# A change to a kernel

A Trainium2 kernel in raw Bass. Each change is traced through the code before it is run; then its result is given, and at the end why.

## The inputs

From the reference program:

~~~python
D_MODEL = 1024
BATCH = 1
SEQ = 512
DEPTH = 1
CHUNK = 64
MEM_LEN = 256
EPS = 1e-6
NEG = -1e30
FOX_HEAD_DIM = 64
D_FOX = 3 * D_MODEL // 4
FOX_HEADS = D_FOX // FOX_HEAD_DIM
Q_BLOCK = 128
D_S5 = 3 * D_MODEL // 4
S5_GROUP = 16
S5_GROUPS = D_S5 // S5_GROUP
S5_STATE = 64
D_MEM = D_MODEL // 2
MEM_HEADS = 4
MEM_HEAD_DIM = D_MEM // MEM_HEADS
N_BRANCH = 3
IN_SIZES = (D_FOX, D_FOX, D_FOX, FOX_HEADS, D_FOX,
            D_S5, D_S5,
            D_MEM, D_MEM,
            N_BRANCH * D_MODEL)
N_IN = sum(IN_SIZES)
DEPTH_2 = 2
HEAD_DIM = 64
A_Q_HEADS = 8
A_KV_HEADS = 2
B_GROUPS = ((128, 1), (512, 4), (2048, 16))
B_HEADS = 4
N_B = len(B_GROUPS)
D_FF = 4 * D_MODEL
GRID_W = 64
ROPE_THETA = 10000.0
A_Q_W = A_Q_HEADS * HEAD_DIM
A_KV_W = A_KV_HEADS * HEAD_DIM
B_W = B_HEADS * HEAD_DIM
IN_SIZES_2 = [A_Q_W, A_KV_W, A_KV_W] + [B_W] * (3 * N_B) + [D_MODEL, D_MODEL]
IN_W = sum(IN_SIZES_2)
IN_SPLITS = [int(v) for v in np.cumsum(IN_SIZES_2)[:-1]]
def setup_inputs(seed=0):
    out = dict(first_inputs(seed))
    for name, value in second_inputs(seed + 1).items():
        if name != "x":
            out[name + "_2"] = value
    return out
def setup_inputs(seed=0):
    import zlib
    import numpy as np
    out = dict(_drawn_inputs(seed))
    spreads = {}
    factors = {'g_norm': 8.0,
     'g_mem_norm': 8.0,
     'g_final': 2.84,
     'b_merge': 8.0,
     'lam_re': 64.0,
     'lam_im': 64.0,
     'log_step': 64.0,
     's5_b_re': 64.0,
     's5_b_im': 64.0,
     's5_c_re': 64.0,
     's5_c_im': 64.0,
     'b_glu': 8.0,
     'g_mix_2': 5.105,
     'q_norm_a_2': 8.0,
     'k_norm_a_2': 8.0,
     'q_norm_b_2': 8.0,
     'k_norm_b_2': 8.0}
    for name, (base, spread) in spreads.items():
        noise = np.random.default_rng([zlib.crc32(name.encode()), seed]).standard_normal(out[name].shape)
        drawn = base * np.exp(spread * noise) if base else spread * noise
        out[name] = __import__('jax').numpy.asarray(drawn.astype(out[name].dtype))
    for name, factor in factors.items():
        out[name] = (out[name] * factor).astype(out[name].dtype)
    return out
~~~

## The kernel

This version passes the check below. Parts that the changes do not touch are left out, as marked.

~~~python
import math
import numpy as np
import concourse.bass as bass
from concourse import mybir
F32 = mybir.dt.float32
F32R = mybir.dt.float32r
I32 = mybir.dt.int32
ALU = mybir.AluOpType
ACT = mybir.ActivationFunctionType
AX_X = mybir.AxisListType.X
P = 128
SEQ = 512
TT = SEQ // P
D = 1024
KD = D // P
# ... lines 16 to 30 left out
LAYERS = 2
A_H, HD, B_H = 8, 64, 4
# ... lines 33 to 44 left out
        self.sem = sem
        self.total = 0
class Stage:
    def __init__(self, K, entry, tensor_entry):
        self.K = K
        self.entry = {e: entry for e in K.seen}
# ... lines 51 to 58 left out
        def _(e):
            for sem, value in self.entry[name].values():
                if self.K.seen[name].get(sem.name, 0) < value:
                    self.K.seen[name][sem.name] = value
                    e.wait_ge(sem, value)
            f(e)
# ... lines 65 to 80 left out
        self.last = {}
        self.seen = {e: {} for e in ("sync", "tensor", "vector", "scalar")}
        self.rms_count = 0
# ... lines 84 to 86 left out
    def sig(self, name):
        if name not in self.signals:
            self.signals[name] = Signal(self.nc.alloc_semaphore(name))
        return self.signals[name]
    def link(self, engine, name, ins):
        s = self.sig(name)
        s.total += 1
        ins.then_inc(s.sem, 1)
        engine.wait_ge(s.sem, s.total)
    def stage(self, entry=None, tensor_entry=None):
        return Stage(self, dict(self.last if entry is None else entry), tensor_entry)
    def close(self, **last):
        for engine, signal in last.items():
            self.last[engine] = (signal.sem, signal.total)
# ... lines 101 to 117 left out
        split = [j for j in range(i, len(self.slabs)) if self.slabs[j][3]]
# ... lines 119 to 121 left out
    def weight_here(self, engine, key):
        if key[1] is None:
            self.slab_here(engine, key[0])
        else:
            engine.wait_ge(self.sig("half_split").sem, self.half_of[key[0]] + min(key[1] + 1, 2))
# ... lines 127 to 133 left out
    for i, (src, _, _, _) in enumerate(K.slabs):
        for turn in K.sync_turns.get(i, ()):
# ... lines 136 to 151 left out
    for i, (_, _, w, split) in enumerate(K.slabs):
# ... lines 153 to 170 left out
    K.first = {}
    def add(name, w, rows, col0, cols, split=True, part=None, pairs=False, width=SLAB_W):
# ... lines 173 to 191 left out
    K.ada_after = {}
    K.ada_slab = {}
# ... lines 194 to 199 left out
        last = len(K.slabs) - 1
        key = (last, 1) if K.slabs[last][3] else (last, None)
        K.ada_after[key] = len(K.slabs)
        K.ada_slab[len(K.slabs)] = (l, i)
        K.done[len(K.slabs)] = (K.sig("ada_scaled").sem, l * 24 + i + 1)
# ... lines 205 to 226 left out
        for b, (pw, rows) in enumerate((("w_proj_fox", 768), ("w_proj_s5", 768), ("w_proj_mem", 512))):
# ... lines 228 to 257 left out
        ins = K.nc.scalar.activation(w[:, k, :], w[:, k, :], ACT.Copy, scale=K.c_act[:, k:k + 1])
# ... lines 259 to 267 left out
def ada_sum(K, pe, slab):
# ... lines 269 to 273 left out
    for c in range(2):
        ins = K.nc.tensor.matmul(K.ps[:, 7, 2 * (n % 2) + c:2 * (n % 2) + c + 1], K.ada_acc[:, n % 2, c * P:(c + 1) * P],
                                 K.ones[:, 0:1], start=True, stop=True)
    ins.then_inc(K.sig("ada_summed").sem, 1)
def ada_take(K, e, slab):
    l, i = K.ada_slab[slab]
    n = l * 24 + i
# ... lines 281 to 287 stand in the diff
    after = after or {}
    N = len(tiles)
    final = {}
    for n, t in enumerate(tiles):
        for m in t:
            if m[5] is not None:
                final[m[5]] = n
                K.weight_used(m[5], made.sem, m0 + n + 1)
    ada = {}
    for key, n in final.items():
        if key in K.ada_after:
            ada.setdefault(max(n - 2, 0), []).append(K.ada_after[key])
    if ada and dve is None:
        raise ValueError("ada's slabs belong to stages in which VectorE takes the tiles")
    bufs = (7 if ada else 8) // banks
    both = act is not None and dve is not None
    on = [n for n in range(N) if act_on is None or act_on(n)]
    acted = lambda n: sum(1 for x in on if x <= n)
    def view(n):
        b = (n % bufs) * banks
        return ps[:, b:b + banks, :]
    with K.stage(entry, arriving[2] if arriving else tensor_entry) as block:
# ... lines 310 to 342 stand in the diff
            @block.scalar
            def _(e):
                j = 0
                for n in range(N):
                    if not both or n in on:
                        e.wait_ge(made.sem, m0 + n + 1)
                        if both and j >= act_lead:
                            e.wait_ge(taken.sem, t0 + on[j - act_lead] + 1)
                        act(e, n, view(n)).then_inc((between if both else taken).sem, 1)
                        j += 1
                    for s in ada.get(n, []):
                        ada_scale(K, e, s)
        if dve is not None:
            @block.vector
            def _(e):
                for n in range(N):
                    e.wait_ge(made.sem, m0 + n + 1)
                    if both:
                        e.wait_ge(between.sem, b0 + acted(n))
                    dve(e, n, view(n)).then_inc(taken.sem, 1)
                    for s in ada.get(n - 2, []):
                        ada_take(K, e, s)
                    for s in ada.get(n, []):
                        ada_add(K, e, s)
                for s in ada.get(N - 2, []) + ada.get(N - 1, []):
                    ada_take(K, e, s)
# ... lines 369 to 372 left out
        K.close(scalar=between)
    n_ada = sum(len(x) for x in ada.values())
    K.sig("ada_taken").total += n_ada
    K.close(tensor=made, vector=taken)
    if n_ada:
        K.close(ada=K.sig("ada_taken"))
class Stream:
    def __init__(self, K, tiles, banks, take, arriving=None, also=None):
        self.K, self.tiles, self.banks, self.take_one = K, tiles, banks, take
        self.arriving, self.also = arriving, also
        self.made, self.taken = K.sig("stream_made"), K.sig("stream_taken")
        self.m0, self.t0 = self.made.total, self.taken.total
        self.fed = self.took = 0
        self.seen = set()
        self.size = len(tiles[0])
        for n, t in enumerate(tiles):
            for m in t:
                K.weight_used(m[5], self.made.sem, self.m0 + n + 1)
        self.made.total += len(tiles)
        self.taken.total += len(tiles)
    def feed(self, pe, upto):
# ... lines 394 to 402 stand in the diff
                    pe.wait_ge(self.taken.sem, self.t0 + before[-1] + 1)
            if key not in self.seen:
                self.seen.add(key)
                K.weight_here(pe, key)
            out = K.ps[0:rows, self.banks[n], cols[0]:cols[1]]
            ins = K.nc.tensor.matmul(out, lhsT, rhs, start=start, stop=stop)
            if stop:
                ins.then_inc(self.made.sem, 1)
# ... lines 411 to 421 left out
def column_tiles(K, slab0, n_tiles, kt, rhs, n=SEQ, bank=0):
    out = []
    for m in range(n_tiles):
        s = slab0
        for _ in range(m // 2):
            s = K.next_slab(s)
        c = (m % 2) * P
        if K.slabs[s][3]:
            hi, lo = K.half(s, m % 2)
            rh, rl = rhs
# ... lines 432 to 438 left out
def token_tiles(K, slab, x):
    hi, lo = K.whole(slab)
    xh, xl = x
    out = []
    for t in range(TT):
        pairs = [p for k in range(KD) for p in ((xh[:, k, t * P:(t + 1) * P], hi[:, k, :]),
                                                (xl[:, k, t * P:(t + 1) * P], hi[:, k, :]),
# ... lines 446 to 457 stand in the diff
    rt = K.region(f"root{K.rms_count}", [P, 2, SEQ], 53248)
    tmp = K.region(f"normed{K.rms_count}", [P, 2, SEQ], 57344)
    root_, rstd = rt[:, 0, 0:n], rt[:, 1, 0:n]
    pair = isinstance(dst, tuple)
    ready, used, root, scaled, high, low = (K.sig(s) for s in (
# ... lines 463 to 490 stand in the diff
        @block.vector
# ... lines 492 to 504 stand in the diff
                if k >= 2 and pair:
                    e.wait_ge(low.sem, l0 + k - 1)
                out = tmp[:, k % 2, 0:n] if pair else dst[:, k, 0:n]
                v.scalar_tensor_tensor(out, src[:, k, 0:n], gain[:, k:k + 1], rstd,
                                       ALU.mult, ALU.mult).then_inc(scaled.sem, 1)
                if pair and k >= 1:
# ... lines 511 to 518 stand in the diff
    before = dict(K.last)
    K.close(scalar=root, vector=scaled)
    if pair:
# ... lines 522 to 527 stand in the diff
    names = ("scores_made", "max_made", "exp_made", "sum_inverted", "probs_made", "probs_turned", "turned_copied",
             "values_made", "values_copied")
    S, M, X, I, Q, T, C, V, N = (K.sig(s) for s in names)
    s0, mm0, x0, i0, q0, t0, c0, v0, n0 = (g.total for g in (S, M, X, I, Q, T, C, V, N))
    U = len(steps)
    wide = max(st["width"] for st in steps) > 512
# ... lines 534 to 597 left out
                            ins = nc.tensor.matmul(s_view(i, u, w)[:, w - P:w], K.ident_half, st["diagonal"],
                                                   start=False, stop=True)
# ... lines 600 to 711 left out
        def turn(pool):
            for i in range(U):
                normalised(pool, i)
# ... lines 715 to 721 left out
    K.close(tensor=V, scalar=C, vector=N)
def exact_exp(K, e, out, x, t, n, p):
    v = K.nc.vector
    step = lambda ins: K.link(e, "dve_step", ins)
# ... lines 726 to 739 left out
    step = lambda ins: K.link(e, "dve_step", ins)
# ... lines 741 to 746 left out
    nc, R = K.nc, K.region
# ... lines 748 to 777 left out
    tmp = R("rotated", [P, G6, NC5], 46720)
# ... lines 779 to 796 left out
    K.fox = dict(qA=qA, kA=kA, vS=vS, forget=forget, causal=causal)
    bb1, bb2 = B1, B2
    ps = K.ps
    loaded, ready, turned, acted = (K.sig(s) for s in ("s5_loaded", "s5_ready", "s5_turned", "s5_acted"))
    spread = K.sig("log_step_spread")
    with K.stage() as block:
        @block.scalar
        def _(e):
            e.dma_start(lamn[:, 0, 0:P5], T["lam_re"][0]).then_inc(loaded.sem, 16)
            e.dma_start(lamn[:, 0, P5:P], T["lam_re"][0]).then_inc(loaded.sem, 16)
            e.dma_start(lamn[:, 1, 0:P5], T["lam_im"][0]).then_inc(loaded.sem, 16)
            e.dma_start(lamn[:, 1, P5:P], T["lam_im"][0]).then_inc(loaded.sem, 16)
            e.dma_start(lscol[:, :], T["log_step"].rearrange("l g -> g l")).then_inc(loaded.sem, 16)
            e.dma_start(B1[0:P5, :, :], T["s5_b_re"][0].rearrange("g p h -> p g h")).then_inc(loaded.sem, 16)
            e.dma_start(B1[P5:P, :, :], T["s5_b_im"][0].rearrange("g p h -> p g h")).then_inc(loaded.sem, 16)
            e.dma_start(crow[:, :, 0:P5], T["s5_c_re"][0].rearrange("(t g) h p -> (g h) t p", t=6)
                        ).then_inc(loaded.sem, 16)
            e.dma_start(crow[:, :, P5:P], T["s5_c_im"][0].rearrange("(t g) h p -> (g h) t p", t=6)
                        ).then_inc(loaded.sem, 16)
    arriving = rms_stage(K, K.xT, SEQ, K.g_norm, K.hT)
    tiles = []
# ... lines 818 to 827 left out
    sq, sk, sv = K.scratch_q, K.scratch_k, K.scratch_v.rearrange("(t p) n -> p t n", p=P)
# ... lines 829 to 849 left out
        rows = staged[:, slot:slot + 2, :].rearrange("p a n -> p (a n)")
# ... lines 851 to 918 left out
        rows = K.scratch_f.rearrange("(o h) n -> o (h n)", o=1).broadcast_to([P, FOX_H * SEQ])
# ... lines 920 to 927 left out
    before = dict(K.last)
# ... lines 929 to 1226 left out
    K.close(vector=d_done, tensor=stream.made, scalar=gelu)
    arriving = (gelu, 0, {}, 1)
    tiles = []
# ... lines 1230 to 1238 left out
        K.link(e, "dve_step", v.scalar_tensor_tensor(th[n % 2], th[n % 2], 1.0, yP[:, n, :], ALU.add, ALU.mult))
# ... lines 1240 to 1242 left out
    tiles_stage(K, tiles, 1, act=glu_act, dve=glu_dve, arriving=arriving, act_lead=2)
    K.close(loads=qb)
# ... lines 1245 to 1247 left out
    nc, R = K.nc, K.region
    v = nc.vector
    xn = R("xn", [P, TT, D], 0)
    rows = R("rows", [P, 2, P], 24576)
# ... lines 1252 to 1254 left out
    at = {}
    r = 0
    for name, n in vec:
        at[name] = r
# ... lines 1259 to 1262 left out
        def _(sp):
            sp.dma_start(K.const[:, :], T["const_main"]).then_inc(ld.sem, 16)
            sp.dma_start(xn[:, :, :], T["x"][0].rearrange("(t p) d -> p t d", p=P)).then_inc(ld.sem, 16)
            for name, n in vec:
                a = T[name]
                a = a.rearrange("l (r n) -> (l r) n", n=P) if len(a.shape) == 2 else a.rearrange("(r n) -> r n", n=P)
                sp.dma_start(rows[at[name]:at[name] + n, 0, :], a).then_inc(ld.sem, 16)
            sp.dma_start(rows[0:96, 1, :], T["b_ada_2"].rearrange("l (r n) -> (l r) n", n=P)).then_inc(ld.sem, 16)
            sp.dma_start(K.b_forget[:, :], T["b_forget"].rearrange("l h -> h l")).then_inc(ld.sem, 16)
        @block.vector
        def _(e):
            v.memset(K.eps[:, :], EPS).then_inc(K.sig("eps_set").sem, 1)
    ld.total += 16 * (4 + len(vec))
    K.sig("eps_set").total += 1
    K.close(loads=ld, vector=K.sig("eps_set"))
    tiles = [[(0, P, 0, rows[0:n_rows, 0, :], None, None, True, True),
              (0, P, P, rows[0:96, 1, :], None, None, True, True)]]
# ... lines 1280 to 1285 left out
    tiles_stage(K, tiles, 1, dve=take)
    col = lambda name, n, off=0: K.cols[:, 0, at[name] + off:at[name] + off + n]
    K.g_norm, K.g_mem_norm, K.g_final = col("g_norm", 8), col("g_mem_norm", 8), col("g_final", 8)
    K.s5_d = col("s5_d", 6)
    K.g_mix = [col("g_mix_2", 8, 8 * l) for l in range(LAYERS)]
    K.g_mlp = [col("g_mlp_2", 8, 8 * l) for l in range(LAYERS)]
    K.c_col = col("c_2", 8)
    K.b_ada = [K.cols[:, 1, 48 * l:48 * l + 48] for l in range(LAYERS)]
# ... lines 1294 to 1296 left out
        def _(e):
            v.tensor_scalar(K.half_b_glu[:, :], col("b_glu", 6), 0.5, None, ALU.mult)
            v.tensor_scalar(K.half_b_merge[:, :], col("b_merge", 24), 0.5, None, ALU.mult).then_inc(ha.sem, 1)
        @block.scalar
        def _(e):
            nc.scalar.activation(K.c_act[:, :], K.c_col, ACT.Silu).then_inc(si.sem, 1)
    ha.total += 1
    si.total += 1
    K.close(vector=ha, scalar=si)
def fox_stages(K, T, away):
    nc, R = K.nc, K.region
# ... lines 1308 to 1311 left out
    K.ident_half = ident_half[:, :]
    K.sig("x_back").total += 16
    K.close(store=away, x_back=K.sig("x_back"))
# ... lines 1315 to 1317 left out
        def _(e):
            v.tensor_copy(causal_half[:, :], causal[:, :])
            v.tensor_copy(ident_half[:, :], K.ident).then_inc(halves.sem, 1)
    halves.total += 1
    K.close(halves=halves)
    probs = R("fox_probs", [P, 3, 2, SEQ], 61440)
    turned = R("fox_turned", [P, 2, 2, SEQ], 87552)
# ... lines 1325 to 1346 left out
        t0, t1 = tmp[:, n % 4, 0, :], tmp[:, n % 4, 1, :]
        K.link(e, "dve_step", v.scalar_tensor_tensor(t1, t0, 1.0, ps[:, 0, :], ALU.add, ALU.mult))
        return v.scalar_tensor_tensor(y[:, n, :], y[:, n, :], 0.5, t1, ALU.mult, ALU.mult)
    tiles_stage(K, column_tiles(K, K.first[slab], n_tiles, KD, K.hT), 1, act=act, dve=dve)
def mem_stages(K, T):
    nc, R = K.nc, K.region
# ... lines 1353 to 1357 left out
    tiles = column_tiles(K, K.first["mk"], 4, KD, memT, n=MEM)
# ... lines 1359 to 1372 left out
    tiles_stage(K, tiles, 1, dve=dve)
    probs = R("mem_probs", [P, 3, 2, MEM], 40960)
    turned = R("mem_turned", [P, 2, 2, MEM], 49152)
# ... lines 1376 to 1389 left out
    tiles = []
    for mp in range(n_pairs):
        for b, (src, kt) in enumerate(branches):
# ... lines 1393 to 1409 left out
        t0, t1 = tmp[:, n % 4, 0, :], tmp[:, n % 4, 1, :]
        if b == 0:
            return v.scalar_tensor_tensor(merged[:, m, :], t0, 1.0, ps[:, 1, :], ALU.add, ALU.mult)
        K.link(e, "dve_step", v.scalar_tensor_tensor(t1, t0, 1.0, ps[:, 1, :], ALU.add, ALU.mult))
# ... lines 1414 to 1417 left out
        K.link(e, "dve_step", v.tensor_copy(parts[0][:, m, :], merged[:, m, :]))
        return v.tensor_tensor(parts[1][:, m, :], merged[:, m, :], parts[0][:, m, :].bitcast(F32), ALU.subtract)
    tiles_stage(K, merge_tiles(K, branches, 4, names), 2, act=act, dve=dve)
def block_one(K, T):
# ... lines 1422 to 1431 left out
        def _(e):
            e.dma_start(away, K.y_s5[:, :, :]).then_inc(sv.sem, 16)
            e.dma_start(K.xT[:, :, :], K.scratch_x.rearrange("(t p) n -> p t n", p=P)).then_inc(K.sig("x_back").sem, 16)
# ... lines 1435 to 1440 left out
        def _(e):
            e.dma_start(memn[:, :, :], T["mem"][0].rearrange("(t p) d -> p t d", p=P)).then_inc(ml.sem, 16)
            e.dma_start(K.y_s5[:, :, :], away).then_inc(sr.sem, 16)
# ... lines 1444 to 1453 left out
    K.close(back=sr)
    merged = R("merged", [P, KD, SEQ], 0)
    tmp = R("merge_tmp", [P, 4, 2, SEQ], 16384)
# ... lines 1457 to 1473 stand in the diff
    v = nc.vector
    TC = R(f"TC{l}", [P, 8, TT, HD], 4096)
    TS = R(f"TS{l}", [P, 8, TT, HD], 4096 + 8192)
    tok = R(f"tok{l}", [P, 9, TT, SLAB_W], 22528)
# ... lines 1478 to 1482 left out
    rl, td = K.sig("rope_loaded"), K.sig("rope_tables")
    r0 = rl.total
    before = dict(K.last)
    with K.stage() as block:
        @block.vector
        def _(e):
            e.wait_ge(rl.sem, r0 + 16 * 9)
            for i in range(8):
# ... lines 1491 to 1495 left out
                for lo in range(0, HD, 2 * half):
                    for x, y in ((lo, lo + half), (lo + half, lo)):
                        gs = gn[:, i, y:y + half].unsqueeze(1).broadcast_to([P, TT, half])
                        ins = v.scalar_tensor_tensor(TS[:, i, :, x:x + half], rope[:, a + 1, :, x:x + half], sc, gs,
# ... lines 1500 to 1504 left out
    first = K.first[f"qkv{l}"]
# ... lines 1506 to 1513 left out
    for i in range(12):
        K.weight_used((first + i, 2), MA.sem, b["qkv_made"] + i + 1)
    with K.stage(before, arriving[2]) as block:
        @block.tensor
        def _(pe):
            for i in range(12):
                if i >= 4:
                    if n_before(i - 3):
                        pe.wait_ge(SC.sem, b["qkv_scaled"] + n_before(i - 3))
                    vt = v_before(i - 3) + (1 if i - 4 >= 2 else 0)
# ... lines 1524 to 1535 stand in the diff
        @block.scalar
        def _(e):
            for i in range(12):
# ... lines 1539 to 1593 left out
def turn_stage(K, turn, stream, paces):
    nc, ps = K.nc, K.ps
    made, acted, taken = (K.sig(s) for s in ("turn_made", "turn_acted", "turn_taken"))
    m0, a0, t0 = made.total, acted.total, taken.total
# ... lines 1598 to 1600 left out
    with K.stage(tensor_entry={}) as block:
# ... lines 1602 to 1618 left out
        def _(e):
            e.wait_ge(K.sig("x_spilled").sem, K.sig("x_spilled").total)
            stream.take(e, paces[0])
            for n in range(len(turn)):
                if n < ACTED:
                    e.wait_ge(made.sem, m0 + n + 1)
                    nc.scalar.activation(turn[n][1], ps[:, n % BUFS, :], ACT.Copy).then_inc(acted.sem, 1)
                stream.take(e, paces[n + 1])
        @block.vector
        def _(e):
            for n in range(ACTED, len(turn)):
                e.wait_ge(made.sem, m0 + n + 1)
                nc.vector.tensor_copy(turn[n][1], ps[:, n % BUFS, :]).then_inc(taken.sem, 1)
    made.total += len(turn)
# ... lines 1633 to 1652 stand in the diff
                        ).then_inc(rl.sem, 16)
            src = [T["q_norm_a_2"][l:l + 1, :], T["k_norm_a_2"][l:l + 1, :]]
            for gi in range(3):
# ... lines 1656 to 1664 stand in the diff
        def _(e):
            e.dma_start(sx, K.xT[:, :, :]).then_inc(xs.sem, 16)
    xs.total += 16
    qkv_stage(K, l, rope, gn, arriving)
# ... lines 1669 to 1683 left out
    turn = []
# ... lines 1685 to 1694 left out
    turned = R(f"turned_a{l}", [P, 2, 2, SEQ], 76800)
# ... lines 1696 to 1701 left out
        def _(e):
            e.dma_start(mask[:, :, :], T["const_mask"].bitcast(mybir.dt.bfloat16).rearrange("p (t n) -> p t n", t=TT)
                        ).then_inc(ml.sem, 16)
# ... lines 1705 to 1721 left out
    turned = [R(f"turned_b{k}{l}", [P, 2, 768], at) for k, at in enumerate((0, 76800))]
    steps = []
    for h in range(B_H // 2):
        for i in range(TT):
            def scores(u, c, n, h=h, i=i):
                rows = slice(u * HD, (u + 1) * HD)
# ... lines 1728 to 1730 left out
            def bias(u, i=i):
# ... lines 1732 to 1735 left out
            steps.append(dict(width=768, chunks=[(0, 256), (256, 256), (SEQ, P), (SEQ + P, P)], scores=scores,
                              bias=bias, diagonal=None, values=values, place=place, whole=whole, apart=True,
# ... lines 1738 to 1742 left out
    split = (R(f"mixed_high{l}", [P, KD, SEQ], 10240, F32R), R(f"mixed_low{l}", [P, KD, SEQ], 65536, F32R))
# ... lines 1744 to 1756 left out
    before, xb, mt = dict(K.last), K.sig("x_back"), K.sig("tile_taken")
    gated = mt.total
    tiles_stage(K, tiles, 2, dve=mix_dve)
    with K.stage(before) as block:
        @block.scalar
        def _(e):
            e.wait_ge(mt.sem, gated + 4)
            e.dma_start(K.xT[:, :, :], sx).then_inc(xb.sem, 16)
    xb.total += 16
    K.close(x_back=xb)
# ... lines 1767 to 1778 stand in the diff
    for what, q in FF_ORDER:
        if what == 2:
            after[len(tiles)] = ended[q]
        for c in range(4):
# ... lines 1783 to 1790 left out
    def ff_dve(e, n, ps):
        what, q, m, j = place[n]
        if what == 2:
            x = residual(m, ps, ada[:, 40:48])
# ... lines 1795 to 1801 stand in the diff
        K.link(e, "dve_step", v.tensor_copy(hi, sq))
        return v.tensor_tensor(lo, sq, hi.bitcast(F32), ALU.subtract)
    tiles_stage(K, tiles, 1, act=ff_act, dve=ff_dve, act_on=lambda n: place[n][0] == 1, after=after,
                arriving=arriving)
# ... lines 1806 to 1819 left out
        def _(sp):
            for j in range(TT):
                sp.dma_start(out[0].rearrange("(i j) d -> i j d", j=4)[:, j, :], K.xo[:, j, :]).then_inc(st.sem, 16)
            sp.wait_ge(st.sem, 16 * TT)
def build(nc, T, out):
    K = Kit(nc)
    K.const = nc.alloc_sbuf_tensor("const", [P, 3 * P + 64], F32)
    K.ident, K.ones, K.swap = (K.const[:, i * P:(i + 1) * P] for i in range(3))
    K.counts = K.const[:, 3 * P:3 * P + 64]
    K.cols = nc.alloc_sbuf_tensor("cols", [P, 2, P], F32)
    K.eps = nc.alloc_sbuf_tensor("eps", [P, 1], F32)
    K.one = K.ones[:, 0:1]
    K.b_forget = nc.alloc_sbuf_tensor("b_forget_col", [FOX_H, 1], F32)
    K.half_b_glu = nc.alloc_sbuf_tensor("half_b_glu", [P, 6], F32)
    K.half_b_merge = nc.alloc_sbuf_tensor("half_b_merge", [P, 24], F32)
# ... lines 1835 to 1841 stand in the diff
    K.negmax = nc.alloc_sbuf_tensor("negmax", [P, 4, 2], F32)
    K.rowmax = nc.alloc_sbuf_tensor("rowmax", [P, 4, 2], F32)
    K.xT = nc.alloc_sbuf_tensor("xT", [P, KD, SEQ], F32)
    K.hT = tuple(nc.alloc_sbuf_tensor(f"hT_{x}", [P, KD, SEQ], F32R) for x in ("high", "low"))
# ... lines 1846 to 1852 left out
    K.scratch_q = nc.dram_tensor("scratch_q", (768, SEQ), F32, kind="Internal").ap()
    K.scratch_k = nc.dram_tensor("scratch_k", (768, SEQ), F32, kind="Internal").ap()
    K.scratch_v = nc.dram_tensor("scratch_v", (SEQ, 768), F32, kind="Internal").ap()
    K.scratch_f = nc.dram_tensor("scratch_f", (FOX_H, SEQ), F32, kind="Internal").ap()
    K.scratch_y = nc.dram_tensor("scratch_y", (768, SEQ), F32, kind="Internal").ap()
    def region(name, shape, offset, dtype=F32):
        return nc.alloc_sbuf_tensor_at(name, shape, dtype, offset=base + offset)
# ... lines 1860 to 1869 left out
        def _(sp):
            load_weights(K, sp)
        @block.gpsimd
        def _(pool):
            split_weights(K, pool)
# ... lines 1875 to 1923 left out
~~~

## The check

Each version is built for the chip and then run in the instruction-level simulator with its race detector on. The run must end, and the outputs must be finite and agree with the reference within bounds. A version can fail by a data race, a semaphore race, a deadlock, NaN or inf, wrong values, a read of memory that it has not written, or a refusal by the build. The simulator fills memory that was never written with NaN and refuses most reads of bytes that still belong to an earlier tile.

## Change 1, to the kernel above

~~~diff
--- before.py
+++ after.py
@@ -281,7 +281,8 @@
     e.wait_ge(K.sig("ada_summed").sem, n + 1)
     K.nc.vector.tensor_tensor(K.ada[:, l, 2 * i:2 * i + 2], K.ps[:, 7, 2 * (n % 2):2 * (n % 2) + 2],
                               K.b_ada[l][:, 2 * i:2 * i + 2], ALU.add).then_inc(K.sig("ada_taken").sem, 1)
-def tiles_stage(K, tiles, banks, act=None, dve=None, act_on=None, after=None, entry=None, arriving=None, tensor_entry=None, act_lead=4):
+def tiles_stage(K, tiles, banks, act=None, dve=None, act_on=None, after=None, entry=None, arriving=None, tensor_entry=None, act_lead=4,
+                also=None):
     nc, ps = K.nc, K.ps
     made, taken, between = (K.sig(s) for s in ("tile_made", "tile_taken", "act_to_dve"))
     m0, t0, b0 = made.total, taken.total, between.total
@@ -310,33 +311,48 @@
         @block.tensor
         def _(pe):
             seen = set()
+            def product(n, j):
+                bank, rows, cols, lhsT, rhs, key, start, stop = tiles[n][j]
+                out = view(n)
+                if key is not None and key not in seen:
+                    seen.add(key)
+                    K.weight_here(pe, key)
+                if rhs is None:
+                    return nc.tensor.transpose(out[0:rows, bank, cols:cols + lhsT.shape[0]], lhsT,
+                                               K.ident[0:lhsT.shape[0], 0:lhsT.shape[0]])
+                return nc.tensor.matmul(out[0:rows, bank, cols[0]:cols[1]], lhsT, rhs, start=start, stop=stop)
+            first = 0
+            if arriving is not None:
+                first = 2
+                size = len(tiles[0])
+                per = 1 if tiles[0][0][5][1] is None else 3
+                for j in range(0, size, per):
+                    pe.wait_ge(arriving[0].sem, arriving[1] + max(j // per + 1, arriving[3]))
+                    for n in range(2):
+                        for x in range(j, j + per):
+                            ins = product(n, x)
+                        if j + per == size:
+                            ins.then_inc(made.sem, 1)
             for n, t in enumerate(tiles):
+                if n < first:
+                    continue
                 if n >= bufs:
                     pe.wait_ge(taken.sem, t0 + n - bufs + 1)
                 if n in after:
                     pe.wait_ge(taken.sem, t0 + after[n] + 1)
-                out = view(n)
-                for j, (bank, rows, cols, lhsT, rhs, key, start, stop) in enumerate(t):
-                    if n == 0 and arriving is not None and (key[1] is None or j % 3 == 0):
-                        k = j if key[1] is None else j // 3
-                        pe.wait_ge(arriving[0].sem, arriving[1] + max(k + 1, arriving[3]))
-                    if key is not None and key not in seen:
-                        seen.add(key)
-                        K.weight_here(pe, key)
-                    if rhs is None:
-                        ins = nc.tensor.transpose(out[0:rows, bank, cols:cols + lhsT.shape[0]], lhsT,
-                                                  K.ident[0:lhsT.shape[0], 0:lhsT.shape[0]])
-                    else:
-                        ins = nc.tensor.matmul(out[0:rows, bank, cols[0]:cols[1]], lhsT, rhs, start=start, stop=stop)
+                for j in range(len(t)):
+                    ins = product(n, j)
                 ins.then_inc(made.sem, 1)
                 for s in ada.get(n - 2, []):
                     ada_sum(K, pe, s)
             for s in ada.get(N - 2, []) + ada.get(N - 1, []):
                 ada_sum(K, pe, s)
-        if act is None and ada:
+        if act is None and (ada or also is not None):
             @block.scalar
             def _(e):
                 for n in range(N):
+                    if also is not None:
+                        also(e, n)
                     for s in ada.get(n, []):
                         ada_scale(K, e, s)
         if act is not None:
@@ -394,9 +410,12 @@
         K = self.K
         while self.fed < upto:
             n, j = divmod(self.fed, self.size)
+            if self.arriving is not None and n < 2:
+                k, x = divmod(self.fed, 6)
+                n, j = x // 3, 3 * k + x % 3
+                if x == 0:
+                    pe.wait_ge(self.arriving[0].sem, self.arriving[1] + k + 1)
             _, rows, cols, lhsT, rhs, key, start, stop = self.tiles[n][j]
-            if n == 0 and j % 3 == 0 and self.arriving is not None:
-                pe.wait_ge(self.arriving[0].sem, self.arriving[1] + j // 3 + 1)
             if j == 0:
                 before = [m for m in range(n) if self.banks[m] == self.banks[n]]
                 if before:
@@ -446,12 +465,15 @@
                                                 (xh[:, k, t * P:(t + 1) * P], lo[:, k, :]))]
         out.append(products(0, P, (0, SLAB_W), pairs, (slab, 2)))
     return out
-def add_square(K, e, x, first, sq):
-    if first:
+def add_square(K, e, x, n, sq):
+    if n == 0:
         return K.nc.vector.tensor_tensor(K.sums, x, x, ALU.mult)
-    K.link(e, "dve_step", K.nc.vector.tensor_tensor(sq, x, x, ALU.mult))
+    ins = K.nc.vector.tensor_tensor(sq, x, x, ALU.mult)
+    if n == KD - 1:
+        return ins
+    K.link(e, "dve_step", ins)
     return K.nc.vector.tensor_tensor(K.sums, K.sums, sq, ALU.add)
-def rms_stage(K, src, n, gain, dst, shift=None, summed=False):
+def rms_stage(K, src, n, gain, dst):
     nc, v = K.nc, K.nc.vector
     K.rms_count += 1
     sq = K.region(f"sq{K.rms_count}", [P, 2, SEQ], 49152)
@@ -463,28 +485,25 @@
         "square_ready", "square_used", "root_ready", "norm_scaled", "norm_high", "norm_low"))
     r0, u0, o0, s0, h0, l0 = ready.total, used.total, root.total, scaled.total, high.total, low.total
     with K.stage() as block:
-        KS = 1 if summed else KD
         @block.scalar
         def _(e):
-            for k in range(0 if summed else KD):
+            for k in range(KD):
                 if k >= 2:
                     e.wait_ge(used.sem, u0 + k - 1)
                 nc.scalar.activation(sq[:, k % 2, 0:n], src[:, k, 0:n], ACT.Square).then_inc(ready.sem, 1)
-            e.wait_ge(used.sem, u0 + KS)
+            e.wait_ge(used.sem, u0 + KD)
             nc.scalar.activation(root_, K.ps[:, 0, 0:n], ACT.Sqrt, bias=K.eps[:, 0:1],
                                  scale=1.0 / D).then_inc(root.sem, 1)
             if pair:
                 for k in range(KD):
                     e.wait_ge(scaled.sem, s0 + k + 1)
-                    nc.scalar.activation(dst[0][:, k, 0:n], tmp[:, k % 2, 0:n], ACT.Identity,
-                                         bias=0.0 if shift is None else shift[:, k:k + 1]).then_inc(high.sem, 1)
+                    nc.scalar.activation(dst[0][:, k, 0:n], tmp[:, k % 2, 0:n], ACT.Copy).then_inc(high.sem, 1)
         @block.tensor
         def _(pe):
-            for k in range(KS):
-                if not summed:
-                    pe.wait_ge(ready.sem, r0 + k + 1)
-                nc.tensor.matmul(K.ps[:, 0, 0:n], K.ones, K.sums[:, 0:n] if summed else sq[:, k % 2, 0:n],
-                                 start=(k == 0), stop=(k == KS - 1)).then_inc(used.sem, 1)
+            for k in range(KD):
+                pe.wait_ge(ready.sem, r0 + k + 1)
+                nc.tensor.matmul(K.ps[:, 0, 0:n], K.ones, sq[:, k % 2, 0:n],
+                                 start=(k == 0), stop=(k == KD - 1)).then_inc(used.sem, 1)
             if pair:
                 for _ in range(9):
                     nc.tensor.matmul(K.ps[:, 1, 0:3 * P], K.ident, K.const[:, 0:3 * P], start=True, stop=True)
@@ -492,13 +511,8 @@
         def _(e):
             def low_part(k):
                 e.wait_ge(high.sem, h0 + k + 1)
-                h = dst[0][:, k, 0:n].bitcast(F32)
-                if shift is None:
-                    x = v.tensor_tensor(dst[1][:, k, 0:n], tmp[:, k % 2, 0:n], h, ALU.subtract)
-                else:
-                    x = v.scalar_tensor_tensor(dst[1][:, k, 0:n], tmp[:, k % 2, 0:n], shift[:, k:k + 1], h, ALU.add,
-                                               ALU.subtract)
-                x.then_inc(low.sem, 1)
+                v.tensor_tensor(dst[1][:, k, 0:n], tmp[:, k % 2, 0:n], dst[0][:, k, 0:n].bitcast(F32), ALU.subtract
+                                ).then_inc(low.sem, 1)
             e.wait_ge(root.sem, o0 + 1)
             K.link(e, "dve_step", v.reciprocal(rstd, root_))
             for k in range(KD):
@@ -511,8 +525,8 @@
                     low_part(k - 1)
             if pair:
                 low_part(KD - 1)
-    ready.total += 0 if summed else KD
-    used.total += KS
+    ready.total += KD
+    used.total += KD
     root.total += 1
     scaled.total += KD
     K.close(tensor=used)
@@ -522,6 +536,134 @@
         high.total += KD
         low.total += KD
         K.close(scalar=high, vector=low)
+    return low, l0, before, 1
+def norm_stage(K, src, gain, dst, shift, sums, last, twice=None):
+    nc, v, ps = K.nc, K.nc.vector, K.ps
+    K.rms_count += 1
+    c = K.rms_count
+    diag = K.region(f"diagonals{c}", [P, 2, TT, P], 49152)
+    wide = K.region(f"rstd{c}", [P, 2, SEQ], 53248)
+    tmp = K.region(f"normed{c}", [P, 2, SEQ], 57344)
+    nar = K.narrow
+    turned, root, diagonal, spread, copied, scaled, high, low = (K.sig(s) for s in (
+        "sums_turned", "root_ready", "diagonal_made", "rstd_spread", "rstd_copied", "norm_scaled", "norm_high",
+        "norm_low"))
+    t0, o0, d0, w0, c0, s0, h0, l0 = (g.total for g in (turned, root, diagonal, spread, copied, scaled, high, low))
+    tiles, outer = K.sig("tile_taken"), K.sig("outer_normed")
+    bank_of = lambda j: ps[:, 7 - j, :]
+    with K.stage({}) as block:
+        @block.scalar
+        def _(e):
+            nc.scalar.activation(nar[:, 6, 0:1], K.eps[:, 0:1], ACT.Sqrt)
+    with K.stage(tensor_entry={}) as block:
+        @block.tensor
+        def _(pe):
+            pe.wait_ge(tiles.sem, tiles.total)
+            def turn(col, a, b):
+                for t in range(TT):
+                    x = slice(t * P, (t + 1) * P)
+                    nc.tensor.matmul(ps[:, 5, col + t:col + t + 1], a[:, x], K.ones[:, 0:1], start=True, stop=False)
+                    ins = nc.tensor.matmul(ps[:, 5, col + t:col + t + 1], b[:, x], K.ones[:, 0:1], start=False, stop=True)
+                ins.then_inc(turned.sem, 1)
+            if twice is not None:
+                squared, summed = twice[0]
+                pe.wait_ge(summed.sem, summed.total)
+                pe.wait_ge(squared.sem, squared.total - 1)
+                turn(TT, twice[3], twice[4])
+                pe.wait_ge(squared.sem, squared.total)
+            turn(0, sums, last)
+            def warm(n):
+                for _ in range(n):
+                    nc.tensor.matmul(ps[:, 1, 0:3 * P], K.ident, K.const[:, 0:3 * P], start=True, stop=True)
+            warm(2 if twice is None else 4)
+            pe.wait_ge(diagonal.sem, d0 + 1)
+            for j in range(2):
+                nc.tensor.matmul(bank_of(j), K.ones, diag[:, 0], start=True, stop=True).then_inc(spread.sem, 1)
+            if twice is not None:
+                nc.tensor.matmul(ps[:, 4, :], K.ones, diag[:, 1], start=True, stop=True).then_inc(spread.sem, 1)
+            warm(3)
+        @block.scalar
+        def _(e):
+            if twice is not None:
+                e.wait_ge(turned.sem, t0 + 1)
+                nc.scalar.activation(nar[:, 0, :], ps[:, 5, TT:2 * TT], ACT.Sqrt, bias=K.eps[:, 0:1], scale=1.0 / D
+                                     ).then_inc(root.sem, 1)
+                e.wait_ge(scaled.sem, s0 + 1)
+                nc.scalar.activation(nar[:, 3, :], nar[:, 2, :], ACT.Sqrt, bias=K.eps[:, 0:1], scale=1.0 / D
+                                     ).then_inc(root.sem, 1)
+            else:
+                e.wait_ge(turned.sem, t0 + 1)
+                nc.scalar.activation(nar[:, 3, :], ps[:, 5, 0:TT], ACT.Sqrt, bias=K.eps[:, 0:1], scale=1.0 / D
+                                     ).then_inc(root.sem, 1)
+            n = 0 if twice is None else 1
+            def round_up(k):
+                e.wait_ge(scaled.sem, s0 + n + k + 1)
+                nc.scalar.activation(dst[0][:, k, :], tmp[:, k % 2, :], ACT.Identity, bias=shift[:, k:k + 1]
+                                     ).then_inc(high.sem, 1)
+            e.wait_ge(spread.sem, w0 + 2)
+            nc.scalar.activation(wide[:, 0, :], bank_of(1), ACT.Copy).then_inc(copied.sem, 1)
+            for k in range(KD):
+                round_up(k)
+                if k == 1 and twice is not None:
+                    e.wait_ge(spread.sem, w0 + 3)
+                    nc.scalar.activation(wide[:, 1, :], ps[:, 4, :], ACT.Copy).then_inc(copied.sem, 1)
+        @block.vector
+        def _(e):
+            step = lambda ins: K.link(e, "dve_step", ins)
+            def diagonals(j, x):
+                return v.tensor_tensor(diag[:, j], K.ident.unsqueeze(1).broadcast_to([P, TT, P]),
+                                       x.unsqueeze(2).broadcast_to([P, TT, P]), ALU.mult)
+            n = 0
+            e.wait_ge(root.sem, o0 + 1)
+            if twice is not None:
+                step(v.reciprocal(nar[:, 1, :], nar[:, 0, :]))
+                e.wait_ge(turned.sem, t0 + 2)
+                step(v.tensor_tensor(nar[:, 2, :], ps[:, 5, 0:TT], nar[:, 1, :], ALU.mult))
+                v.tensor_tensor(nar[:, 2, :], nar[:, 2, :], nar[:, 1, :], ALU.mult).then_inc(scaled.sem, 1)
+                diagonals(1, nar[:, 1, :])
+                e.wait_ge(root.sem, o0 + 2)
+                step(v.reciprocal(nar[:, 4, :], nar[:, 3, :]))
+                step(v.tensor_tensor(nar[:, 4, :], nar[:, 4, :], nar[:, 1, :], ALU.mult))
+                n = 1
+            else:
+                step(v.reciprocal(nar[:, 4, :], nar[:, 3, :]))
+            diagonals(0, nar[:, 4, :]).then_inc(diagonal.sem, 1)
+            def low_part(k):
+                e.wait_ge(high.sem, h0 + k + 1)
+                v.scalar_tensor_tensor(dst[1][:, k, :], tmp[:, k % 2, :], shift[:, k:k + 1], dst[0][:, k, :].bitcast(F32),
+                                       ALU.add, ALU.subtract).then_inc(low.sem, 1)
+            e.wait_ge(spread.sem, w0 + 1)
+            for k in range(KD):
+                if k == 2:
+                    e.wait_ge(copied.sem, c0 + 1)
+                if k >= 2:
+                    e.wait_ge(low.sem, l0 + k - 1)
+                v.scalar_tensor_tensor(tmp[:, k % 2, :], src[:, k, :], gain[:, k:k + 1],
+                                       wide[:, 0, :] if k >= 2 else bank_of(0), ALU.mult, ALU.mult).then_inc(scaled.sem, 1)
+                if k >= 1:
+                    low_part(k - 1)
+            low_part(KD - 1)
+            if twice is not None:
+                e.wait_ge(copied.sem, c0 + 2)
+                for k in range(KD):
+                    ins = v.scalar_tensor_tensor(twice[2][:, k, :], src[:, k, :], twice[1][:, k:k + 1], wide[:, 1, :],
+                                                 ALU.mult, ALU.mult)
+                ins.then_inc(outer.sem, 1)
+    n = 0 if twice is None else 1
+    turned.total += 1 + n
+    root.total += 1 + n
+    diagonal.total += 1
+    spread.total += 2 + n
+    copied.total += 1 + n
+    scaled.total += KD + n
+    high.total += KD
+    low.total += KD
+    K.close(tensor=spread)
+    before = dict(K.last)
+    K.close(scalar=high, vector=low)
+    if twice is not None:
+        outer.total += 1
+        K.close(vector=outer)
     return low, l0, before, 1
 def attention_stage(K, steps, probs, turned, first_slab, stream=None, paces=None):
     nc, ps = K.nc, K.ps
@@ -1457,17 +1599,34 @@
     split = (R("merged_high", [P, KD, SEQ], 32768, F32R), R("merged_low", [P, KD, SEQ], 49152, F32R))
     merge_stage(K, [(K.y_fox, 6), (K.y_s5, 6), (K.y_mem, 4)],
                 lambda mp, b: (K.first[f"merge{mp}{b}g"], K.first[f"merge{mp}{b}p"]), K.half_b_merge, merged, tmp, split)
-    K.sums = R("squares_summed", [P, SEQ], 97664)[:, :]
+    rope_loads(K, T, 0)
+    sums = [R(f"squares_summed{x}", [P, SEQ], 24576 + 2048 * x)[:, :] for x in range(2)]
     xq = R("x_by_residue", [P, KD, SEQ], 0)
-    square = R("square", [P, 1, SEQ], 65536)
+    square = R("square", [P, 2, 2, SEQ], 16384)
+    added, squared, summed = K.sig("tile_taken"), K.sig("outer_squared"), K.sig("outer_summed")
+    added0 = added.total
     def out_dve(e, n, ps):
+        if 2 <= n:
+            e.wait_ge(squared.sem, 2 * n)
+            for x in range(2):
+                a = square[:, 0, x, :] if n == 2 else sums[x]
+                ins = v.tensor_tensor(sums[x], a, square[:, (n - 1) % 2, x, :], ALU.add)
+            ins.then_inc(summed.sem, 1)
         by_residue = lambda a: a.rearrange("p (i j) -> p j i", j=4)
-        K.link(e, "dve_step", v.scalar_tensor_tensor(
+        return v.scalar_tensor_tensor(
             xq[:, n, :].rearrange("p (j i) -> p j i", j=4), by_residue(ps[:, 0, :]), 0.5, by_residue(K.xT[:, n, :]),
-            ALU.mult, ALU.add))
-        return add_square(K, e, xq[:, n, :], n == 0, square[:, 0, :])
-    tiles_stage(K, column_tiles(K, K.first["out"], KD, KD, split), 1, dve=out_dve)
-    rms_stage(K, xq, SEQ, K.g_final, K.xT, summed=True)
+            ALU.mult, ALU.add)
+    def out_squares(e, n):
+        e.wait_ge(added.sem, added0 + n + 1)
+        if n >= 2:
+            e.wait_ge(summed.sem, n - 1)
+        nc.scalar.activation(square[:, n % 2, 0, :], xq[:, n, :], ACT.Square).then_inc(squared.sem, 1)
+        nc.scalar.activation(square[:, n % 2, 1, :], xq[:, n, :], ACT.Square, scale=K.g_final[:, n:n + 1]
+                             ).then_inc(squared.sem, 1)
+    tiles_stage(K, column_tiles(K, K.first["out"], KD, KD, split), 1, dve=out_dve, also=out_squares)
+    squared.total += 2 * KD
+    summed.total += KD - 2
+    K.outer = (xq, (squared, summed), sums, [square[:, (KD - 1) % 2, x, :] for x in range(2)])
 QK = {0: 0, 1: 0, 2: 1, 3: 2, 4: 3, 6: 4, 7: 5, 9: 6, 10: 7}
 def qkv_stage(K, l, rope, gn, arriving):
     nc, R = K.nc, K.region
@@ -1524,12 +1683,16 @@
                     if vt:
                         pe.wait_ge(VT.sem, b["qkv_v_taken"] + vt)
                 K.weight_here(pe, (first + i, 2))
-                for t, tile in enumerate(token_tiles(K, first + i, K.hT)):
+                tiles = token_tiles(K, first + i, K.hT)
+                order = [(t, j) for t in range(TT) for j in range(3 * KD)]
+                if i == 0:
+                    order = [(t + u, 3 * k + x) for u in range(2) for k in range(KD) for t in (0, 2) for x in range(3)]
+                for t, j in order:
                     out = K.ps[:, (i % 4) * 2 + t // 2, (t % 2) * SLAB_W:(t % 2 + 1) * SLAB_W]
-                    for j, (_, _, _, lhsT, rhs, _, start, stop) in enumerate(tile):
-                        if i == 0 and t == 0 and j % 3 == 0:
-                            pe.wait_ge(arriving[0].sem, arriving[1] + j // 3 + 1)
-                        ins = nc.tensor.matmul(out, lhsT, rhs, start=start, stop=stop)
+                    _, _, _, lhsT, rhs, _, start, stop = tiles[t][j]
+                    if i == 0 and t == 0 and j % 3 == 0:
+                        pe.wait_ge(arriving[0].sem, arriving[1] + j // 3 + 1)
+                    ins = nc.tensor.matmul(out, lhsT, rhs, start=start, stop=stop)
                 ins.then_inc(MA.sem, 1)
         def psv(i, n):
             return K.ps[:, (i % 4) * 2:(i % 4) * 2 + 2, :].rearrange("p b (u n) -> p (b u) n", u=2)[:, :, 0:n]
@@ -1633,20 +1796,11 @@
     acted.total += ACTED
     taken.total += len(turn) - ACTED
     K.close(tensor=made, scalar=acted, vector=taken)
-def layer(K, T, l):
-    nc, R = K.nc, K.region
-    v = nc.vector
-    gains = K.gains
-    ada = K.ada[:, l, :]
-    ga, rl = K.sig("gains_ready"), K.sig("rope_loaded")
-    rope = R(f"rope{l}", [P, 4, TT, HD], 0)
-    gn = R(f"gn{l}", [P, 8, HD], 20480)
+def rope_loads(K, T, l):
+    rl = K.sig("rope_loaded")
+    rope, gn = K.region(f"rope{l}", [P, 4, TT, HD], 78848), K.region(f"gn{l}", [P, 8, HD], 76800)
+    K.rope = rope, gn
     with K.stage() as block:
-        @block.vector
-        def _(e):
-            for i, (at, g) in enumerate(((8, K.g_mix[l]), (32, K.g_mlp[l]))):
-                v.scalar_tensor_tensor(gains[:, i, :], ada[:, at:at + 8], 1.0, g, ALU.add, ALU.mult)
-            v.tensor_scalar(gains[:, 2, :], ada[:, 16:24], 0.5, None, ALU.mult).then_inc(ga.sem, 1)
         @block.scalar
         def _(e):
             e.dma_start(rope[:, :, :, :], T["const_rope"].rearrange("p (a t d) -> p a t d", a=4, t=TT)
@@ -1656,9 +1810,32 @@
                 src += [T["q_norm_b_2"][l, gi:gi + 1, :], T["k_norm_b_2"][l, gi:gi + 1, :]]
             for i, a in enumerate(src):
                 e.dma_start(gn[:, i, :], a.broadcast_to([P, HD])).then_inc(rl.sem, 16)
+def layer(K, T, l):
+    nc, R = K.nc, K.region
+    v = nc.vector
+    gains = K.gains
+    ada = K.ada[:, l, :]
+    ga = K.sig("gains_ready")
+    rope, gn = K.rope
+    with K.stage() as block:
+        @block.vector
+        def _(e):
+            for i, (at, g) in enumerate(((8, K.g_mix[l]), (32, K.g_mlp[l]))):
+                v.scalar_tensor_tensor(gains[:, i, :], ada[:, at:at + 8], 1.0, g, ALU.add, ALU.mult)
+            if l == 0:
+                K.link(e, "gains_ready", v.tensor_scalar(gains[:, 2, :], ada[:, 16:24], 0.5, None, ALU.mult))
+                v.tensor_tensor(gains[:, 3, :], gains[:, 0, :], K.g_final, ALU.mult).then_inc(ga.sem, 1)
+            else:
+                v.tensor_scalar(gains[:, 2, :], ada[:, 16:24], 0.5, None, ALU.mult).then_inc(ga.sem, 1)
     ga.total += 1
-    K.close(vector=ga)
-    arriving = rms_stage(K, K.xT, SEQ, gains[:, 0, :], K.hT, shift=ada[:, 0:8], summed=l > 0)
+    if l == 0:
+        K.close(vector=ga)
+        xq, squared, sums, last = K.outer
+        arriving = norm_stage(K, xq, gains[:, 3, :], K.hT, ada[:, 0:8], sums[1], last[1],
+                              (squared, K.g_final, K.xT, sums[0], last[0]))
+    else:
+        K.close(gains=ga)
+        arriving = norm_stage(K, K.xT, gains[:, 0, :], K.hT, ada[:, 0:8], K.sums, K.square_last)
     sx, xs = K.scratch_x.rearrange("(t p) n -> p t n", p=P), K.sig("x_spilled")
     with K.stage() as block:
         @block.scalar
@@ -1767,12 +1944,15 @@
     def residual(m, ps, gate):
         return v.scalar_tensor_tensor(K.xT[:, m, :], ps[:, 0, :], gate[:, m:m + 1], K.xT[:, m, :], ALU.mult, ALU.add)
     K.sums = R(f"squares_summed{l}", [P, SEQ], 97664)[:, :]
-    square = R(f"squared{l}", [P, 2, SEQ], 81920)
+    square = R(f"squared{l}", [P, 2, SEQ], 84992)
+    K.square_last = square[:, 0, :]
     def out_dve(e, n, ps):
         K.link(e, "dve_step", residual(n, ps, gains[:, 2, :]))
-        return add_square(K, e, K.xT[:, n, :], n == 0, square[:, 0, :])
+        return add_square(K, e, K.xT[:, n, :], n, square[:, 0, :])
     tiles_stage(K, column_tiles(K, K.first[f"out{l}"], KD, KD, split), 1, dve=out_dve, arriving=(mt, gated, before, 5))
-    arriving = rms_stage(K, K.xT, SEQ, gains[:, 1, :], K.hT, shift=ada[:, 24:32], summed=True)
+    arriving = norm_stage(K, K.xT, gains[:, 1, :], K.hT, ada[:, 24:32], K.sums, K.square_last)
+    if l + 1 < LAYERS:
+        rope_loads(K, T, l + 1)
     hid = [R(f"hidden_{x}{l}", [P, 2, KD, SEQ], i * 32768, F32R) for i, x in enumerate(("high", "low"))]
     rel = R(f"relu{l}", [P, 4, SEQ], 65536)
     tiles, place, after, ended, made = [], [], {}, {}, 0
@@ -1795,7 +1975,7 @@
             if q < 3 or l == LAYERS - 1:
                 return x
             K.link(e, "dve_step", x)
-            return add_square(K, e, K.xT[:, m, :], m == 0, square[:, 0, :])
+            return add_square(K, e, K.xT[:, m, :], m, square[:, 0, :])
         sq, r = square[:, j % 2, :], rel[:, j % 4, :]
         hi, lo = (h[:, q % 2, m, :] for h in hid)
         K.link(e, "dve_step", v.tensor_tensor(sq, r, r, ALU.mult))
@@ -1835,7 +2015,8 @@
     K.c_act = nc.alloc_sbuf_tensor("c_act", [P, KD], F32)
     K.ada = nc.alloc_sbuf_tensor("ada", [P, LAYERS, 48], F32)
     K.ada_acc = nc.alloc_sbuf_tensor("ada_acc", [P, 2, SLAB_W], F32)
-    K.gains = nc.alloc_sbuf_tensor("gains", [P, 3, KD], F32)
+    K.gains = nc.alloc_sbuf_tensor("gains", [P, 4, KD], F32)
+    K.narrow = nc.alloc_sbuf_tensor("narrow", [P, 7, TT], F32)
     K.rowsum = nc.alloc_sbuf_tensor("rowsum", [P, 4, 2], F32)
     K.rowrec = nc.alloc_sbuf_tensor("rowrec", [P, 4, 2], F32)
     K.small = nc.alloc_sbuf_tensor("small", [P, 2, 4, 16], F32)
~~~

### Trace

1. Hunks in order.
- `tiles_stage` gains `also`. With `arriving` set, tiles 0 and 1 are interleaved per k; `also` runs on ScalarE.
- `Stream.feed` gets the same interleave.
- `add_square` stops at the square for the last tile. `rms_stage` loses `shift` and `summed`.
- `norm_stage` is new: regions 49152 to 61440, `K.narrow`, PSUM banks 1, 4, 5, 6, 7, eight semaphores plus `outer_normed`.
- The block-one tail gets `rope_loads`, two sums at 24576, `square` at 16384, `outer_squared` and `outer_summed`.
- `qkv_stage` reorders i = 0. `layer` uses `gains[:, 3]` and `norm_stage`. `squared{l}` moves to 84992.
- `build` adds `gains` [P,4,8] and `narrow` [P,7,4].

2. `tiles_stage`: is the first pair complete? With 24 products per tile and `per = 3`, j runs 0, 3, ..., 21. Each trip waits `max(j // 3 + 1, arriving[3])`, then does products j..j+2 of tile 0 and of tile 1. At j = 21 both tiles increment `made`, tile 0 first, giving m0+1 and m0+2. `if n < first: continue` skips both afterwards. They sit in views 0 and 1, different banks for `banks == 1`, so each tile's `start=True` clears only its own bank's bits. `m[5]` keys are still waited once each through `seen`.

3. Does tile 1 now enter bank 1 too early? For `out{l}` the tuple is `(mt, gated, before, 5)`. The mix stage uses two banks per tile; with four buffers, mix tile 4 sits in banks 0 and 1 and is taken at count 5. The first wait is for `max(1, 5)`, so both banks are free. For the MLP tiles bank 1 held only warm-up products from the same engine. For glu the tuple is `(gelu, 0, {}, 1)`, and the s5 stage's banks are left out; that remains open.

4. `Stream.feed`: fed = 0 gives n 0, j 0; fed = 3 gives n 1, j 0; fed = 47 gives k 7, x 5, n 1, j 23. Each k is waited at x = 0. Tile 0 now finishes at fed = 45 rather than 23. Whether `take` asks for it earlier depends on left-out paces and lines; no cycle is shown.

5. `out_dve` and `out_squares`, squares first. At n = 0 and 1 ScalarE waits `added0 + n + 1` and writes slots 0 and 1. `out_dve(2)` waits `squared >= 4`, adds slots 0 and 1 into `sums`, and makes `summed` 1. `out_squares(2)` waits `summed >= 1` and overwrites slot 0. `out_dve(3)` waits 6 and adds slot 0; `out_dve(4)` waits 8 and adds slot 1, and so on. `out_dve(7)` waits 14 and adds tile 6; tile 7 stays in slot 1, which is the `(KD - 1) % 2` passed on. Totals 16 and 6 match.
Is the unlinked read of `sums` at n = 3 ordered after its write at n = 2? `squared >= 6` needs `out_squares(2)`, which waits for tile 2's `taken`, a later VectorE instruction than that write. The chain closes it. No cycle appears, as `out_squares(n)` waits only on `out_dve(n)`, which waits only on squares below n.

6. Space under those buffers: xq is 0–16384, `square` 16384–24576, sums 24576–28672. These lie over `merged` and `merge_tmp`, finished by the stage entry, and below `merged_high` at 32768. The `rope` and `gn` loads at 76800–82944 start under `K.stage()`, after the merge closes.
For the second layer's load: hidden 0–65536, relu to 73728, squared 84992–89088, sums 97664. None overlaps 76800–82944. `mixed_low` ends at 81920 and its reader, TensorE, is closed by `spread`. Nine DMAs match `r0 + 16 * 9`.

7. `norm_stage` arithmetic. `turn` makes per-token sums in a column; `diag` times ones spreads x[q,t] over partitions. In the double case, nar1 = 1/sqrt(mean xq² + eps), nar2 = sum((g·xq)²)·nar1², nar3 = sqrt(nar2/D + eps), nar4 = nar1/nar3. With `gains[:, 3] = gains[:, 0] * K.g_final` that equals the two norms in sequence. xT gets xq·g_final·nar1. The values agree.

8. Its semaphores. In the double case `scaled` goes to s0+1 at nar2, which ScalarE awaits; then `round_up(k)` waits s0+1+k+1. `low_part(k-1)` waits `high` k, and tmp slot k%2 is reused after `low >= k-1`. Totals are `scaled` 9, `spread` 3, `copied` 2, `root` 2, `turned` 2, matching. ScalarE needs spread 3 before `round_up(2)`; TensorE issues it without waiting for anything later. No hang. Each dependent VectorE pair on nar1 to nar4 passes through `step` or a cross-engine wait.

9. In the stage with `tensor_entry={}`, TensorE waits only `tiles.total`. In the single case the last `taken` is the square of tile 7, after the last `sums` add on VectorE. Double case: it also waits `summed.total` and `squared`. Bank 7 is written after `diagonal`, behind any `ada_take` on VectorE. Banks 4, 6 and 7 have their readers finish before `low` reaches 8: VectorE waits `copied` for bank 6, and bank 4's copy precedes `round_up(2)` on ScalarE. Bank 5's reads precede `diagonal`.

10. Bank 5 within the double case: `turn(TT, ...)` increments `turned`, ScalarE then reads columns 4–7, while TensorE goes on to `turn(0, ...)` in columns 0–3 after `squared.total`. Nothing orders that read against those writes. The bytes are disjoint, but the Trainium skill (PSUM page) says a TensorE write and a ScalarE read of one bank and quadrant collide even at disjoint columns.
Does the check see banks or bytes? The passing `ada_sum` and `ada_take` alternate `2 * (n % 2)` in bank 7 between TensorE and VectorE, a layout useful only if one column pair may be written while the other is read. Their waits are partly left out, so this is evidence, not proof. It stays the main risk.

11. The tail of the double case: VectorE still reads `wide[:, 1, :]` (55296–57344) and xq after `low` reaches 8. tok slot 8 starts at 55296. `K.close(vector=outer)` puts `outer` in `K.last`, and VectorE, which writes tok, waits for it on entering the first stage of `qkv_stage`, so tok waits. TC at 4096 over xq is written by VectorE later, behind that same wait for `outer`. The spill of xT uses `K.stage()` and waits `outer` too.

12. `qkv_stage`, i = 0: order (0,0..2), (2,0..2), (0,3..5), ..., then t = 1 and 3. t = 0 and 2 are banks 0 and 1; t = 1 opens bank 0 only after t = 0 ended. The wait at t = 0 covers t = 2. The last product is t = 3, carrying `MA`.

13. `layer`: for l = 0 the link takes `ga` to 1 and the next instruction to 2; total is 2. `gains` has four rows. For l = 1, `K.close(gains=ga)` keeps the entry. One PSUM operand per VectorE instruction holds throughout.

14. Weighing: values, counts and space close on the printed lines. Bank 5 in step 10 would come first as a bank conflict if the detector counts banks; the glu bank 1 and stream paces rest on unseen lines. The riskiest new read whose bytes close is `wide[:, 1, :]` after `low`, closed by `K.close(vector=outer)`. The forecast is a pass, with the bank conflict as the alternative.

Verdict before the run: it passes the check (chance of passing: 62 in 100).

### Result

The version failed with a data race.

~~~text
PsumBankConflict: PSUM bank conflict (core 0): Activation READ(ps) and the earlier PE WRITE(ps) both use PSUM bank 5, partitions 0-31, and nothing orders them: the earlier instruction is PE instruction #3052 and engine Activation is only synchronized with PE instructions through #3044.
Prior Instruction I-6112 :  PE Matmult out=[dt.float32@ps_set+2563:[[4096, 128], [1, 1]]] in=[dt.float32@const_set+128:[[448, 128], [1, 1]], dt.float32@square_5723_set+1920:[[2048, 128], [1, 128]]] start_tensor_calc=False stop_tensor_calc=True tile_size=(128, 128) tile_position=(0, 0)  update:S[sums_turned]++1
Current Instruction I-6130 : ACT Activation wait:S[sums_turned]>=1 out=[dt.float32@narrow_set:[[28, 128], [1, 4]]] in=[dt.float32@ps_set+2564:[[4096, 128], [1, 4]], dt.float32@eps_set:[[1, 128], [1, 1]], 0.0009765625, 0] func=ActivationFunctionType.Sqrt  update:S[root_ready]++1
~~~

## Trying a fix

Step 10 found this: `Activation READ` is I-6130 on `ps_set+2564`, bank 5 columns 4 to 7; PE #3052 is I-6112, column 3 of `turn(0, sums, last)`. ScalarE is ordered only through #3044. The first sums need another bank; bank 4 keeps both turns free to run.

~~~diff
--- before.py
+++ after.py
@@ -560,9 +560,9 @@
         def _(pe):
             pe.wait_ge(tiles.sem, tiles.total)
-            def turn(col, a, b):
+            def turn(bank, a, b):
                 for t in range(TT):
                     x = slice(t * P, (t + 1) * P)
-                    nc.tensor.matmul(ps[:, 5, col + t:col + t + 1], a[:, x], K.ones[:, 0:1], start=True, stop=False)
-                    ins = nc.tensor.matmul(ps[:, 5, col + t:col + t + 1], b[:, x], K.ones[:, 0:1], start=False, stop=True)
+                    nc.tensor.matmul(ps[:, bank, t:t + 1], a[:, x], K.ones[:, 0:1], start=True, stop=False)
+                    ins = nc.tensor.matmul(ps[:, bank, t:t + 1], b[:, x], K.ones[:, 0:1], start=False, stop=True)
                 ins.then_inc(turned.sem, 1)
             if twice is not None:
@@ -570,7 +570,7 @@
                 pe.wait_ge(summed.sem, summed.total)
                 pe.wait_ge(squared.sem, squared.total - 1)
-                turn(TT, twice[3], twice[4])
+                turn(4, twice[3], twice[4])
                 pe.wait_ge(squared.sem, squared.total)
-            turn(0, sums, last)
+            turn(5, sums, last)
             def warm(n):
                 for _ in range(n):
@@ -587,5 +587,5 @@
             if twice is not None:
                 e.wait_ge(turned.sem, t0 + 1)
-                nc.scalar.activation(nar[:, 0, :], ps[:, 5, TT:2 * TT], ACT.Sqrt, bias=K.eps[:, 0:1], scale=1.0 / D
+                nc.scalar.activation(nar[:, 0, :], ps[:, 4, 0:TT], ACT.Sqrt, bias=K.eps[:, 0:1], scale=1.0 / D
                                      ).then_inc(root.sem, 1)
                 e.wait_ge(scaled.sem, s0 + 1)
~~~

ScalarE now reads bank 4 while `turn(5, sums, last)` writes bank 5. The later spread into bank 4 waits for `diagonal`, which follows `root`, which follows the read. On entry bank 4's tiles are covered by `tiles.total`. No count or space changes. The remaining risk is a second fault behind this one, in the later layers or in left-out lines. Chance of passing: 80 in 100.

The patched version passed the check.

The run confirms that moving the first sums to bank 4 removes the conflict, with the bank's later spread ordered behind the read; the patched version was not run on a chip. The patch cures the fault: ScalarE's read and the second `turn` no longer share a bank, and no wait was added. It gives up only the packing of both sums into bank 5. A wait by TensorE on `root` before the second `turn` would also order the read first; that version was not run.

## Why change 1 failed

The deciding rule is in the Trainium skill's PSUM page: accesses by two engines to one bank and quadrant must be ordered, disjoint columns included. Before the change, `rms_stage` put its sum in bank 0, ScalarE read it after the last `used`, and the warm-up products went to bank 1.

A chip would be harmed whenever the accesses overlap: the page reports `PSUM_COLLISION` and mostly wrong read data. Nothing in the failing version prevents the overlap. The chip case is not run.

The trace in hindsight. Step 10 found the exact pair and the rule, then weakened it: "Does the check see banks or bytes?" It inferred from the alternation `2 * (n % 2)` in `ada_sum` and `ada_take` that disjoint columns of a bank may be used at once. An alternating column index shows no concurrent access; waits may still order the pair, so it was no evidence against the page's plain rule. The check lists races, and the rule is by bank × quadrant.

What would have settled it was printed: `ps[:, 5, col + t:col + t + 1]` for both calls, the ScalarE read of `ps[:, 5, TT:2 * TT]`, and only `pe.wait_ge(squared.sem, squared.total)` between the turns.

Step 9's "Bank 5's reads precede `diagonal`" is true but orders them only before the later spreading products, not before the second `turn`. The same order is what makes bank 4 safe in the patched version, whose only later writer in the stage is a spreading product. Step 14 then ranked an unordered bank conflict, already established, below a pass. Step 4's "fed = 45 rather than 23" mixes two counts: tile 0's last product is now at fed = 44 where it was at 23, so the tile is complete once fed reaches 45 where it was 24.

To carry over. When a change lets two different engines access one PSUM bank in the same quadrants, check that the two accesses are ordered, whether each is a read or a write; here it was ScalarE's read of one matmul result against TensorE's writes of another. Disjoint columns in the same quadrants give no protection.
